# Start-up reordering: prompt normalisation split over two engines, parameter-row transpose moved, modulation and weight-load order changed

A Trainium2 kernel in raw Bass, reviewed for correctness before it was run.

## The reference

~~~python
import jax, jax.numpy as jnp
from jax import lax
import numpy as np
D_MODEL = 1024
BATCH = 1
SEQ = 512
DEPTH = 1
DEC_BATCH = 8
DEC_SEQ = 1
PAST_LEN = 2048
PAGE_SIZE = 128
ATT_HEADS = 8
ATT_HEAD_DIM = 64
ATT_WIDTH = ATT_HEADS * ATT_HEAD_DIM
MOBA_BLOCK = 256
MOBA_TOPK = 3
ATT_QUERY_CHUNK = 64
M_HEADS = 4
M_WIDTH = D_MODEL
M_V_DIM = M_WIDTH // M_HEADS
M_QK_DIM = M_V_DIM // 2
M_QK_WIDTH = M_HEADS * M_QK_DIM
M_CONV = 4
M_CHUNK = 64
NORM_EPS = 1e-6
NEG_SCORE = -1e30
COLUMN_WIDTHS = (ATT_WIDTH, ATT_WIDTH, ATT_WIDTH, ATT_WIDTH, 2 * M_QK_WIDTH, M_WIDTH, M_WIDTH, M_WIDTH,
                 2 * M_HEADS, D_MODEL, D_MODEL)
kernel_name = "moba_mlstm_gated_parallel_decoder_step"
F32 = jnp.float32
def rms_norm(x, g):
    xf = x.astype(F32)
    y = xf * lax.rsqrt(jnp.mean(xf * xf, axis=-1, keepdims=True) + NORM_EPS)
    return (y * g.astype(F32)).astype(x.dtype)
def split_columns(z):
    parts, start = [], 0
    for w in COLUMN_WIDTHS:
        parts.append(z[..., start:start + w])
        start += w
    return parts
def moba_rows(q, k_means, t, ksel):
    j = t // MOBA_BLOCK
    nb = k_means.shape[2]
    s = jnp.einsum('bhqd,bhnd->bhqn', q.astype(F32), k_means)
    past = jnp.arange(nb, dtype=jnp.int32)[None, :] < j[:, None]
    s = jnp.where(past, s, NEG_SCORE)
    _, idx = lax.top_k(s, ksel)
    own = jnp.broadcast_to(j[:, None], idx.shape[:-1] + (1,)).astype(idx.dtype)
    blocks = jnp.concatenate([idx, own], axis=-1)
    block_ok = jnp.concatenate([idx < j[:, None], jnp.ones(own.shape, bool)], axis=-1)
    pos = blocks[..., None] * MOBA_BLOCK + jnp.arange(MOBA_BLOCK, dtype=jnp.int32)
    valid = block_ok[..., None] & (pos <= t[:, None, None])
    shp = pos.shape[:3] + (-1,)
    return pos.reshape(shp), valid.reshape(shp)
def block_attend(q, k_rows, v_rows, valid):
    s = jnp.einsum('bhqd,bhqrd->bhqr', q, k_rows).astype(F32) * (ATT_HEAD_DIM ** -0.5)
    p = jax.nn.softmax(jnp.where(valid, s, NEG_SCORE), axis=-1)
    return jnp.einsum('bhqr,bhqrd->bhqd', p.astype(v_rows.dtype), v_rows)
def moba_prompt(q, k, v):
    B, S = q.shape[:2]
    qh, kh, vh = (t.transpose(0, 2, 1, 3) for t in (q, k, v))
    nb = -(-S // MOBA_BLOCK)
    pad = nb * MOBA_BLOCK - S
    k_means = jnp.pad(kh.astype(F32), ((0, 0), (0, 0), (0, pad), (0, 0)))
    k_means = k_means.reshape(B, ATT_HEADS, nb, MOBA_BLOCK, ATT_HEAD_DIM).sum(3) / MOBA_BLOCK
    ksel = min(MOBA_TOPK, max(nb - 1, 1))
    qc = ATT_QUERY_CHUNK if S % ATT_QUERY_CHUNK == 0 else S
    nqc = S // qc
    q_chunks = jnp.moveaxis(qh.reshape(B, ATT_HEADS, nqc, qc, ATT_HEAD_DIM), 2, 0)
    t_chunks = jnp.arange(S, dtype=jnp.int32).reshape(nqc, qc)
    gather = jax.vmap(jax.vmap(lambda src, idx: src[idx]))
    def body(inp):
        q_blk, t = inp
        pos, valid = moba_rows(q_blk, k_means, t, ksel)
        pos = jnp.clip(pos, 0, S - 1)
        return block_attend(q_blk, gather(kh, pos), gather(vh, pos), valid)
    out = lax.map(body, (q_chunks, t_chunks))
    out = jnp.moveaxis(out, 0, 2).reshape(B, ATT_HEADS, S, ATT_HEAD_DIM)
    return out.transpose(0, 2, 1, 3).reshape(B, S, ATT_WIDTH)
def rows_from_cache(pool, layer, new, page_table, pos):
    DB, Qn, H = new.shape[:3]
    P = page_table.shape[1] * PAGE_SIZE
    b_idx = jnp.arange(DB, dtype=jnp.int32)[:, None, None, None]
    h_idx = jnp.arange(H, dtype=jnp.int32)[None, :, None, None]
    pp = jnp.clip(pos, 0, P - 1)
    page = page_table[b_idx, pp // PAGE_SIZE]
    past = pool[layer, page, pp % PAGE_SIZE, h_idx]
    fresh = new[b_idx, jnp.clip(pos - P, 0, Qn - 1), h_idx]
    return jnp.where((pos < P)[..., None], past, fresh.astype(past.dtype))
def moba_sample(q, k, v, cache_k, cache_v, page_table, layer):
    DB, Qn = q.shape[:2]
    n_pages = page_table.shape[1]
    P = n_pages * PAGE_SIZE
    nb = -(-(P + Qn) // MOBA_BLOCK)
    ksel = min(MOBA_TOPK, max(nb - 1, 1))
    page_sums = cache_k[layer, page_table].astype(F32).sum(2)
    page_block = jnp.arange(n_pages, dtype=jnp.int32) * PAGE_SIZE // MOBA_BLOCK
    t = P + jnp.arange(Qn, dtype=jnp.int32)
    sums = (jax.ops.segment_sum(jnp.moveaxis(page_sums, 1, 0), page_block, num_segments=nb)
            + jax.ops.segment_sum(jnp.moveaxis(k.astype(F32), 1, 0), t // MOBA_BLOCK, num_segments=nb))
    k_means = jnp.transpose(sums / MOBA_BLOCK, (1, 2, 0, 3))
    qh = q.transpose(0, 2, 1, 3)
    pos, valid = moba_rows(qh, k_means, t, ksel)
    k_rows = rows_from_cache(cache_k, layer, k, page_table, pos)
    v_rows = rows_from_cache(cache_v, layer, v, page_table, pos)
    out = block_attend(qh, k_rows.astype(qh.dtype), v_rows, valid)
    return out.transpose(0, 2, 1, 3).reshape(DB, Qn, ATT_WIDTH).astype(q.dtype)
def mlstm_cell(q, k, v, i_pre, f_pre, C0, n0, m0):
    B, H, L = q.shape[:3]
    lc = M_CHUNK if L % M_CHUNK == 0 else L
    nc = L // lc
    def chunks(a):
        return jnp.moveaxis(a.reshape((B, H, nc, lc) + a.shape[3:]), 2, 0)
    causal = jnp.tril(jnp.ones((lc, lc), bool))
    logf = jax.nn.log_sigmoid(f_pre)
    def step(carry, inp):
        C, n, m = carry
        qc, kc, vc, ic, lfc = inp
        b = jnp.cumsum(lfc, axis=-1)
        d = jnp.where(causal, b[..., :, None] - b[..., None, :] + ic[..., None, :], -jnp.inf)
        inter = b + m[..., None]
        m_t = jnp.maximum(inter, d.max(-1))
        w = jnp.exp(d - m_t[..., None])
        a = jnp.exp(inter - m_t)
        s = jnp.einsum('bhtd,bhsd->bhts', qc, kc) * w
        num = a[..., None] * jnp.einsum('bhvd,bhtd->bhtv', C, qc) + jnp.einsum('bhts,bhsv->bhtv', s, vc)
        den = a * jnp.einsum('bhd,bhtd->bht', n, qc) + s.sum(-1)
        h = num / jnp.maximum(jnp.abs(den), jnp.exp(-m_t))[..., None]
        g = b[..., -1:] - b + ic
        m_new = jnp.maximum(b[..., -1] + m, g.max(-1))
        ws = jnp.exp(g - m_new[..., None])
        a_end = jnp.exp(b[..., -1] + m - m_new)
        C_new = a_end[..., None, None] * C + jnp.einsum('bhs,bhsv,bhsd->bhvd', ws, vc, kc)
        n_new = a_end[..., None] * n + jnp.einsum('bhs,bhsd->bhd', ws, kc)
        return (C_new, n_new, m_new), h
    (C, n, m), h = lax.scan(step, (C0, n0, m0),
                            (chunks(q), chunks(k), chunks(v), chunks(i_pre), chunks(logf)))
    h = jnp.moveaxis(h, 0, 2).reshape(B, H, L, M_V_DIM)
    return h, C, n, m
def mlstm_branch(qk_pre, v, o_pre, if_pre, conv_buf, C0, n0, m0, w_conv, b_conv, m_norm_g):
    B, L, ch = qk_pre.shape
    xp = jnp.concatenate([conv_buf.astype(qk_pre.dtype), qk_pre], axis=1)
    qk = lax.conv_general_dilated(xp, w_conv.astype(xp.dtype)[:, None, :], (1,), 'VALID',
                                  dimension_numbers=('NWC', 'WIO', 'NWC'), feature_group_count=ch)
    qk = jax.nn.silu(qk + b_conv.astype(qk.dtype))
    q, k = jnp.split(qk, 2, axis=-1)
    def to_heads(a, d):
        return a.reshape(B, L, M_HEADS, d).transpose(0, 2, 1, 3).astype(F32)
    qh = to_heads(q, M_QK_DIM)
    kh = to_heads(k, M_QK_DIM) * (M_QK_DIM ** -0.5)
    vh = to_heads(v, M_V_DIM)
    gates = if_pre.transpose(0, 2, 1)
    h, C, n, m = mlstm_cell(qh, kh, vh, gates[:, :M_HEADS], gates[:, M_HEADS:],
                            C0.astype(F32), n0.astype(F32), m0.astype(F32))
    h = h.transpose(0, 2, 1, 3)
    h = h * lax.rsqrt(jnp.mean(h * h, axis=-1, keepdims=True) + NORM_EPS)
    h = h * m_norm_g.astype(F32).reshape(M_HEADS, M_V_DIM)
    h = h.reshape(B, L, M_WIDTH) * jax.nn.sigmoid(o_pre.astype(F32))
    return h.astype(v.dtype), xp[:, -(M_CONV - 1):], C, n, m
def layer(x, c, attend, conv_buf, C0, n0, m0, w_ada, b_ada, norm_g, w_in, b_if, w_conv, b_conv,
          m_norm_g, w_att, w_mlstm, w_out):
    B, L, _ = x.shape
    mod = jax.nn.silu(c) @ w_ada + b_ada
    shift, scale, gate = jnp.split(mod, 3, axis=-1)
    h = rms_norm(x, norm_g) * (1 + scale[:, None]) + shift[:, None]
    aq, ak, av, az, mqk, mv, mo, mz, mif, ga, gm = split_columns(h @ w_in)
    def att_heads(a):
        return a.reshape(B, L, ATT_HEADS, ATT_HEAD_DIM)
    k_rows, v_rows = att_heads(ak), att_heads(av)
    ya = attend(att_heads(aq), k_rows, v_rows)
    ym, conv_new, C, n, m = mlstm_branch(mqk, mv, mo, mif.astype(F32) + b_if.astype(F32), conv_buf,
                                         C0, n0, m0, w_conv, b_conv, m_norm_g)
    ya = (ya * jax.nn.silu(az)) @ w_att
    ym = (ym * jax.nn.silu(mz)) @ w_mlstm
    u = jax.nn.sigmoid(ga) * ya + jax.nn.sigmoid(gm) * ym
    y = x + gate[:, None] * (u @ w_out)
    return y, k_rows, v_rows, C, n, m, conv_new
def setup_inputs(seed: int = 0) -> dict:
    key = jax.random.key(seed)
    ks = jax.random.split(key, 24)
    n_pages = PAST_LEN // PAGE_SIZE
    n_phys = (DEC_BATCH * n_pages * 5) // 4
    d_in = sum(COLUMN_WIDTHS)
    def nrm(k, shape, s=1.0):
        return s * jax.random.normal(k, shape, F32)
    page_table = jax.random.permutation(ks[0], n_phys)[:DEC_BATCH * n_pages]
    page_table = page_table.reshape(DEC_BATCH, n_pages).astype(jnp.int32)
    b_if = jnp.concatenate([nrm(ks[1], (DEPTH, M_HEADS), 0.1),
                            jnp.linspace(3.0, 6.0, M_HEADS, dtype=F32)[None] + nrm(ks[2], (DEPTH, M_HEADS), 0.1)],
                           axis=-1)
    return {
        "x_prompt": nrm(ks[3], (BATCH, SEQ, D_MODEL)),
        "x_sample": nrm(ks[4], (DEC_BATCH, DEC_SEQ, D_MODEL)),
        "cache_k": nrm(ks[5], (DEPTH, n_phys, PAGE_SIZE, ATT_HEADS, ATT_HEAD_DIM)),
        "cache_v": nrm(ks[6], (DEPTH, n_phys, PAGE_SIZE, ATT_HEADS, ATT_HEAD_DIM)),
        "state_C": nrm(ks[7], (DEPTH, DEC_BATCH, M_HEADS, M_V_DIM, M_QK_DIM)),
        "state_n": nrm(ks[8], (DEPTH, DEC_BATCH, M_HEADS, M_QK_DIM)),
        "state_m": nrm(ks[9], (DEPTH, DEC_BATCH, M_HEADS), 0.5),
        "state_conv": nrm(ks[10], (DEPTH, DEC_BATCH, M_CONV - 1, 2 * M_QK_WIDTH)),
        "page_table": page_table,
        "c_prompt": nrm(ks[11], (BATCH, D_MODEL)),
        "c_sample": nrm(ks[12], (DEC_BATCH, D_MODEL)),
        "w_ada": nrm(ks[13], (DEPTH, D_MODEL, 3 * D_MODEL), 0.5 * D_MODEL ** -0.5),
        "b_ada": nrm(ks[14], (DEPTH, 3 * D_MODEL), 0.02),
        "norm_g": 1.0 + nrm(ks[15], (DEPTH, D_MODEL), 0.05),
        "w_in": nrm(ks[16], (DEPTH, D_MODEL, d_in), D_MODEL ** -0.5),
        "b_if": b_if,
        "w_conv": nrm(ks[17], (DEPTH, M_CONV, 2 * M_QK_WIDTH), M_CONV ** -0.5),
        "b_conv": nrm(ks[18], (DEPTH, 2 * M_QK_WIDTH), 0.02),
        "m_norm_g": 1.0 + nrm(ks[19], (DEPTH, M_WIDTH), 0.05),
        "w_att": nrm(ks[20], (DEPTH, ATT_WIDTH, D_MODEL), ATT_WIDTH ** -0.5),
        "w_mlstm": nrm(ks[21], (DEPTH, M_WIDTH, D_MODEL), M_WIDTH ** -0.5),
        "w_out": nrm(ks[22], (DEPTH, D_MODEL, D_MODEL), D_MODEL ** -0.5),
        "final_g": 1.0 + nrm(ks[23], (D_MODEL,), 0.05),
    }
def reference(x_prompt, x_sample, cache_k, cache_v, state_C, state_n, state_m, state_conv, page_table,
              c_prompt, c_sample, w_ada, b_ada, norm_g, w_in, b_if, w_conv, b_conv, m_norm_g,
              w_att, w_mlstm, w_out, final_g):
    B = x_prompt.shape[0]
    xp, xs = x_prompt, x_sample
    outs_p, outs_s = [], []
    for l in range(DEPTH):
        w = (w_ada[l], b_ada[l], norm_g[l], w_in[l], b_if[l], w_conv[l], b_conv[l], m_norm_g[l],
             w_att[l], w_mlstm[l], w_out[l])
        conv0 = jnp.zeros((B, M_CONV - 1, 2 * M_QK_WIDTH), xp.dtype)
        C0 = jnp.zeros((B, M_HEADS, M_V_DIM, M_QK_DIM), F32)
        n0 = jnp.zeros((B, M_HEADS, M_QK_DIM), F32)
        m0 = jnp.zeros((B, M_HEADS), F32)
        xp, *st_p = layer(xp, c_prompt, moba_prompt, conv0, C0, n0, m0, *w)
        attend_s = lambda q, k, v, l=l: moba_sample(q, k, v, cache_k, cache_v, page_table, l)
        xs, *st_s = layer(xs, c_sample, attend_s, state_conv[l], state_C[l], state_n[l], state_m[l], *w)
        outs_p.append(st_p)
        outs_s.append(st_s)
    k_p, v_p, C_p, n_p, m_p, conv_p = [jnp.stack([o[i] for o in outs_p]) for i in range(6)]
    k_s, v_s, C_s, n_s, m_s, conv_s = [jnp.stack([o[i] for o in outs_s]) for i in range(6)]
    y_prompt = rms_norm(xp, final_g)
    y_sample = rms_norm(xs, final_g)
    return (y_prompt, y_sample, k_p, v_p, C_p, n_p, m_p, conv_p, k_s, v_s, C_s, n_s, m_s, conv_s)
_drawn_inputs = setup_inputs
def setup_inputs(seed=0):
    import zlib
    import numpy as np
    out = dict(_drawn_inputs(seed))
    spreads = {}
    factors = {'cache_k': 8.0, 'cache_v': 8.0, 'm_norm_g': 8.0}
    for name, (base, spread) in spreads.items():
        noise = np.random.default_rng([zlib.crc32(name.encode()), seed]).standard_normal(out[name].shape)
        drawn = base * np.exp(spread * noise) if base else spread * noise
        out[name] = __import__('jax').numpy.asarray(drawn.astype(out[name].dtype))
    for name, factor in factors.items():
        out[name] = (out[name] * factor).astype(out[name].dtype)
    return out
~~~

## The kernel before

This version passed the check below.

Parts that the change does not touch are left out, as marked.

~~~python
from contextlib import ExitStack
import concourse.bass as bass
from concourse import mybir
ALU = mybir.AluOpType
ACT = mybir.ActivationFunctionType
F32 = mybir.dt.float32
F32R = mybir.dt.float32r
I32 = mybir.dt.int32
AX = mybir.AxisListType.X
P = 128
D = 1024
KT = D // P
T = 512
TT = T // P
B = 8
NT = T + B
HALF = NT // 2
AH, DH = 8, 64
AW = AH * DH
PAIRS = AW // P
MH, MQ, MV = 4, 128, 256
PAGE, PAGES = 128, 16
NBLK = 8
TOPK = 3
EPS = 1e-6
NEG = -1e30
SCALE = DH ** -0.5
KSCALE = MQ ** -0.5
CQ, CK, CV, CZ = 0, 512, 1024, 1536
CMQK, CMV, CMO, CMZ = 2048, 3072, 4096, 5120
CIF, CGA, CGM = 6144, 6152, 7176
T_ATT, T_ML = 0, 16
T_GATE = T_ML + 32
T_WA = T_GATE + 16
T_WM = T_WA + 8
T_OUT = T_WM + 8
T_ALL = T_OUT + 8
STEP_PAGES = 4
KV_SLOTS = 4
V_G, V_MG, V_BC, V_WC, V_BA = 0, 8, 16, 24, 56
V_ROWS = V_BA + 24
# ... lines 42 to 54 left out
def decoder_step(nc, I, O):
# ... lines 56 to 68 left out
    with ExitStack() as ctx:
        names = set()
        def sb(name, shape, dt=F32):
            return ctx.enter_context(nc.sbuf_tensor("sb_" + name, shape, dt))
        def sem(name):
            assert name not in names
            names.add(name)
            return ctx.enter_context(nc.semaphore(name))
        ps = ctx.enter_context(nc.psum_tensor("ps", [P, 8, 512], F32))
# ... lines 78 to 100 left out
        with nc.sbuf_tensor("sb_gated", [P, 6240], F32) as gated:
# ... lines 102 to 111 left out
        with nc.sbuf_tensor("sb_arenaA", [P, 10240], F32) as arenaA:
# ... lines 113 to 122 left out
        with nc.sbuf_tensor("sb_kqr", [B, 2304], F32R) as kqr:
# ... lines 124 to 127 left out
        with nc.sbuf_tensor("sb_arenaB", [P, 11904], F32) as arenaB:
# ... lines 129 to 188 left out
        ss = sb("ss", [P, 5])
        rstd = sb("rstd", [P, 5])
        G = sb("G", [P, 5, 2 * MH])
        gf = sb("gf", [P, 5, MH])
# ... lines 193 to 201 left out
        MR = sb("MR", [MH, T])
# ... lines 203 to 254 left out
        pool_mult = sem("pool_mult")
        consts, ss_set, c_silu, c_T, v_col = (
            sem(n) for n in ("consts", "ss_set", "c_silu", "c_T", "v_col"))
        ada_used, ada_ev, t_mod, mod_rdy, x_sq, x_var, x_std, x_nrm = (
            sem(n) for n in ("ada_used", "ada_ev", "t_mod", "mod_rdy", "x_sq", "x_var", "x_std", "x_nrm"))
        t_x, xT_act, xT_dve = (sem(n) for n in ("t_x", "xT_act", "xT_dve"))
        h_dve, h_hi, h_lo, qp_ev, q_mm, q_ev, if_hi, if_lo = (
            sem(n) for n in ("h_dve", "h_hi", "h_lo", "qp_ev", "q_mm", "q_ev", "if_hi", "if_lo"))
# ... lines 263 to 288 left out
        ADA_COLS = (1024, 1536, 0, 512, None, 2048, 2560)
        W_Q = 4
        block = ctx.enter_context(nc.Block())
        @block.sync
        def _(sp):
# ... lines 294 to 302 left out
                else:
                    sp.wait_ge(pair_free[s % 4 // 2], 2 * h + s // 4)
                step(pages_v, s, 32 * h + 4 * s)
            def step(pages, s, first):
                for i in range(STEP_PAGES):
                    number = sp.value_load(ptab[0:1, bass.ds(first + i, 1)], min_val=0, max_val=n_phys - 1)
                    sp.dma_start(page[:, s % 4, i * AW:(i + 1) * AW],
                                 pages[:, bass.ds(number, 1), :].rearrange("t o n -> t (o n)")
                                 ).then_inc(ld_page[s % 4], 16)
            sp.dma_start(cN[0:B, :], I["c_sample"]).then_inc(ld_c, 16)
            sp.dma_start(cN[B:B + 1, :], I["c_prompt"]).then_inc(ld_c, 16)
            sp.dma_start(xt, x_p.rearrange("(j p) d -> p j d", p=P)).then_inc(ld_x, 16)
            sp.dma_start(xsN, x_s).then_inc(ld_x, 16)
            def ada_block(i):
                if i >= 2:
                    sp.wait_ge(ada_used, i - 1)
                src = w_in[:, :, CQ:CQ + AW] if i == W_Q else w_ada[:, :, ADA_COLS[i]:ADA_COLS[i] + 512]
                sp.dma_start(ada[:, i % 2], src).then_inc(ld_ada[i % 2], 16)
            ada_block(0)
            ada_block(1)
            sp.dma_start(ptab[:, :], I["page_table"].rearrange("b n -> (b n)").rearrange("(o n) -> o n", o=1)
                         ).then_inc(ld_small, 16)
            sp.dma_start(bif[:, :], I["b_if"][0:1].broadcast_to([P, 2 * MH])).then_inc(ld_small, 16)
            sp.dma_start(wif[:, :, :], w_in[:, :, CIF:CIF + 2 * MH]).then_inc(ld_small, 16)
            sp.dma_start(m0[:, :], I["state_m"][0]).then_inc(ld_small, 16)
            sp.dma_start(stC, I["state_conv"][0].rearrange("b j d -> (b j) d")).then_inc(ld_st, 16)
            ada_block(2)
            ada_block(3)
            for j in range(4):
                tile(j, T_ATT + j, w_in[:, :, (CQ, CK, CV, CZ)[j]:(CQ, CK, CV, CZ)[j] + P])
                if j >= 1:
                    ada_block(3 + j)
            sp.wait_ge(ld_small, 64)
            def att_tile(j, t):
                return w_in[:, :, bass.ds(t * P + (CQ, CK, CV, CZ)[j], P)]
            def ml_tile(j, h):
                col, by = ((CMQK, MQ), (CMQK + MH * MQ, MQ), (CMV, MV), (CMV + P, MV), (CMO, MV), (CMO + P, MV),
                           (CMZ, MV), (CMZ + P, MV))[j]
                return w_in[:, :, bass.ds(h * by + col, P)]
            def gate_tile(j, t):
                return w_in[:, :, bass.ds(t * 2 * P + (j // 2) * P + (CGA, CGM)[j % 2], P)]
            def four(w):
                return lambda j, t: w[:, :, bass.ds(t * 4 * P + j * P, P)]
            sp.wait_ge(ada_used, 7)
            def attention(t, following, tt_):
                n = T_ATT + 4 * t + 4
                tile(0, n, following(0, tt_))
                tile(1, n + 1, following(1, tt_))
                for s in range(8):
                    if s in (2, 4):
                        tile(1 + s // 2, n + 1 + s // 2, following(1 + s // 2, tt_))
                    key_pages(s, t)
            with sp.Fori(0, PAIRS - 1) as t:
                attention(t, att_tile, t + 1)
            attention(PAIRS - 1, ml_tile, 0)
            sp.wait_ge(qbc_mm, 2 * PAIRS)
            sp.dma_start(qsN[:, :], I["state_n"][0].rearrange("b h d -> b (h d)")).then_inc(ld_n, 16)
            def mlstm(h, following, hh):
                n = T_ML + 8 * h + 4
# ... lines 362 to 410 left out
        def _(pe):
            mm = nc.tensor.matmul
            tr = nc.tensor.transpose
            def ztile(j, n, xH, xL, ks=KT, part_ready=None):
                pe.wait_ge(lo_done, 2 * n + 9)
                pe.wait_ge(z_free, n + 1)
                s = j % 2
                for k in range(ks):
                    if k == ks // 2:
                        last.then_inc(z_half, 1)
                        pe.wait_ge(lo_done, 2 * n + 10)
                    if part_ready:
                        pe.wait_ge(part_ready, 2 + k + (part_ready is u_lo))
                    for w, xs_ in ((wH, (xH, xL)), (wL, (xH,))):
                        for x in xs_:
                            for a in range(2):
                                last = mm(ps[:, 2 * s + a, 0:HALF], w[:, s, k, :], x[:, k, a * HALF:(a + 1) * HALF],
                                          start=(k == 0 and w is wH and x is xH), stop=(k == ks - 1 and w is wL))
                last.then_inc(z_done, 1)
            pe.sem_inc(z_done, 2)
            pe.sem_inc(z_half, 2)
            pe.wait_ge(consts, 1)
            pe.wait_ge(c_silu, 1)
            for k in range(KT):
                last = tr(ps[:, 4, 9 * k:9 * k + 9], cN[:, k * P:(k + 1) * P], ident[0:9, 0:9])
            last.then_inc(t_x, 1)
            pe.wait_ge(c_T, 1)
            def modulation(i, bank):
                pe.wait_ge(ld_ada[i % 2], 16 * (i // 2 + 1))
                for k in range(KT):
                    g = k % 4
                    last = mm(ps[32 * g:32 * g + 32, bank, :], (hS if i == W_Q else cT)[:, k, :], ada[:, i % 2, k, :],
                              start=(k < 4), stop=(k >= 4))
                last.then_inc(ada_used, 1)
            def mod_turn(count, slot, bank, col):
                pe.wait_ge(ada_ev, count)
                for j in range(4):
                    last = mm(ps[:, bank, col + 9 * j:col + 9 * j + 9], modp[:, slot, j * P:(j + 1) * P], groupsum[:, :],
                              start=True, stop=True)
                last.then_inc(t_mod, 1)
            pe.wait_ge(consts, 2)
            modulation(0, 0)
            pe.wait_ge(ld_vec, 80)
            tr(ps[:, 5, 0:V_ROWS], vrow, ident[0:V_ROWS, 0:V_ROWS]).then_inc(t_x, 1)
            pe.wait_ge(v_col, 1)
            pe.wait_ge(x_nrm, 1)
            for k in range(KT):
                if k >= 4:
                    pe.wait_ge((xT_act, xT_dve)[k % 2], k // 2 - 1)
                for j in range(TT):
                    last = tr(ps[:, 4 + k % 4, j * P:(j + 1) * P], xt[:, j, k * P:(k + 1) * P], ident[:, :])
                last.then_inc(t_x, 1)
            pe.wait_ge(xT_act, 3)
            for k in range(KT):
                last = tr(ps[:, 4, B * k:B * k + B], xsN[:, k * P:(k + 1) * P], ident[0:B, 0:B])
            last.then_inc(t_x, 1)
            pe.wait_ge(ld_st, 16)
            pe.wait_ge(xT_act, 4)
            for k in range(KT):
                last = tr(ps[:, 6, 24 * k:24 * k + 24], stC[:, k * P:(k + 1) * P], ident[0:24, 0:24])
            last.then_inc(t_x, 1)
            mod_turn(1, 0, 2, 0)
            modulation(1, 1)
            mod_turn(2, 1, 2, 36)
            modulation(2, 0)
            mod_turn(3, 0, 3, 0)
            modulation(3, 1)
            mod_turn(4, 1, 3, 36)
            def gate_logits():
                pe.wait_ge(if_lo, 1)
                pe.wait_ge(xT_dve, 5)
                for k in range(KT):
                    for x in (hH, hL):
                        for bank, cols in ((4, slice(0, T // 2)), (5, slice(T // 2, NT))):
                            last = mm(ps[0:4 * MH, bank, 0:cols.stop - cols.start], wif2[:, k, :], x[:, k, cols],
                                      start=(k == 0 and x is hH), stop=(k == KT - 1 and x is hL))
                last.then_inc(gt_mm, 1)
            def qk(e, t):
                r = slice(DH * e, DH * e + DH)
                if e == 1:
                    pe.wait_ge(pt4_ev, 2 * t + 2)
                for q, b, c in (((2, 5, 0), (0, 5, 384), (1, 6, 0), (3, 4, 0)),
                                ((3, 4, 0), (2, 5, 0), (0, 5, 384), (1, 6, 0)))[e]:
                    if e == 0 and b == 4:
                        pe.wait_ge(qbc_rdy, 2 * t + 1)
                    if e == 1 and q == 2:
                        pe.wait_ge(pt_ev, 2 * t + 2)
                    last = mm(ps[:, b, c:c + (q + 1) * P], qT[r, q * P:(q + 1) * P], kT[r, 0:(q + 1) * P],
                              start=True, stop=True)
                last.then_inc(qk_done, 1)
            def ptrans(e):
                for k, b, c in ((0, 4, 0), (1, 5, 0), (3, 5, 384), (2, 6, 0)):
                    for q in range(k, TT):
                        last = tr(ps[:, b, c + (q - k) * P:c + (q - k + 1) * P], prA[:, e, q, k * P:(k + 1) * P],
                                  ident[:, :])
                last.then_inc(pt_mm, 1)
            def pv(e):
# ... lines 508 to 515 left out
            def attention(t, before):
# ... lines 517 to 521 left out
                else:
                    gate_logits()
                    modulation(W_Q, 7)
                ztile(1, n + 1, hH, hL)
                if not before:
# ... lines 527 to 529 left out
                    pe.wait_ge(gt_ev, 1)
                    modulation(5, 5)
                    pe.wait_ge(consts, 3)
                    pe.wait_ge(q_ev, 1)
# ... lines 534 to 537 left out
                    last.then_inc(g_mm, 1)
                    modulation(6, 4)
                    pe.wait_ge(g_dve, 3)
                    for j in range(TT):
# ... lines 542 to 545 left out
                    last.then_inc(g_pe, 1)
                    mod_turn(5, 1, 6, 0)
                    mod_turn(6, 0, 6, 36)
                    pe.wait_ge(q_lo, 1)
                    pe.wait_ge(mod_rdy, 3)
# ... lines 551 to 556 left out
                if not before:
                    pe.wait_ge(g_dve, 4)
                    for j in range(TT):
                        last = tr(ps[0:MH, 7, j * P:(j + 1) * P], ec[:, j, :], ident[:, :])
                    last.then_inc(g_pe, 1)
                ztile(2, n + 2, hH, hL)
                if not before:
                    pe.wait_ge(g_dve, 5)
                    for j in range(TT):
                        last = tr(ps[:, 7, MH * j:MH * j + MH], MR[:, j * P:(j + 1) * P], ident[0:MH, 0:MH])
                    last.then_inc(g_pe, 1)
                    pe.wait_ge(g_dve, 6)
                pe.wait_ge(ya_done, t + 1)
                for j in range(TT):
                    last = tr(ps[:, 7, j * P:(j + 1) * P], kT[:, j * P:(j + 1) * P], ident[:, :])
                last.then_inc(kn_mm, 1)
                ztile(3, n + 3, hH, hL)
                pe.wait_ge(kn_ev, t + 1)
                pe.wait_ge(z_free, n + 5)
                for j in range(TT):
                    last = tr(ps[:, 7, j * P:(j + 1) * P], vT[:, j * P:(j + 1) * P], ident[:, :])
                last.then_inc(vn_mm, 1)
                pe.wait_ge(pnorm, 2 * t + 1)
# ... lines 580 to 599 left out
            def mlstm(h, first):
# ... lines 601 to 615 left out
                if first:
                    pe.wait_ge(sel_dve, 4)
                    tr(ps[0:B * AH, 7, 0:P], mxA[:, :], ident[:, :]).then_inc(sel_pe, 1)
                    pe.wait_ge(sel_dve, 5)
                    mm(ps[:, 7, 128:192], ones[0:B * AH, :], dg64[:, :], start=True, stop=True).then_inc(sel_pe, 1)
# ... lines 621 to 626 left out
                for u in range(2):
                    if u == 1:
                        pe.wait_ge(vt_ev, 2 * h + 1)
                    for j in range(TT):
                        last = tr(ps[:, 7, j * P:(j + 1) * P], mvT[:, u, j * P:(j + 1) * P], ident[:, :])
                    last.then_inc(vt_mm, 1)
                    if not first:
# ... lines 634 to 642 left out
                for j in range(TT):
                    last = tr(ps[:, 6, j * P:(j + 1) * P], qkc[:, 1, j * P:(j + 1) * P], ident[:, :])
                last.then_inc(kt_mm, 1)
                pe.wait_ge(vt_ev, 2 * h + 2)
# ... lines 647 to 672 left out
                for u in range(2):
                    for j in range(TT):
                        last = tr(ps[:, 4 + u, j * P:(j + 1) * P], hn[:, j, u * P:(u + 1) * P], ident[:, :])
                last.then_inc(ht_mm, 1)
            ztile(0, T_ML, hH, hL)
# ... lines 678 to 688 left out
            for a in range(2):
                for t in range(PAIRS):
                    last = tr(ps[0:B, 5 + a, t * P:(t + 1) * P], qkvS[:, 1 + a, t, :], ident[:, :])
            last.then_inc(sel_pe, 1)
            ztile(3, T_ML + 3, hH, hL)
# ... lines 694 to 713 left out
            for k in range(KT):
                last = tr(ps[0:11, 4 + k // 4, (k % 4) * P:(k % 4 + 1) * P], preS[:, k, :], ident[:, :])
            last.then_inc(sam_pe, 1)
            ztile(2, T_GATE + 2, hH, hL)
            pe.wait_ge(sam_dve, 3)
            pe.wait_ge(sam_act, 2)
            for k in range(KT):
                last = tr(ps[0:B, 4 + k // 4, (k % 4) * P:(k % 4 + 1) * P], cvS[:, (k + 4) % KT, :], ident[:, :])
            last.then_inc(sam_pe, 1)
            ztile(3, T_GATE + 3, hH, hL)
# ... lines 724 to 761 left out
            def out_turn(s, j):
                pe.wait_ge(ot_rdy, j + 1)
                pe.wait_ge(y_acc, j + 1)
                for i in range(TT):
                    tr(ps[:, 4 + 2 * s, i * P:(i + 1) * P], oT[:, s, i * P:(i + 1) * P], ident[:, :])
                tr(ps[0:B, 5 + 2 * s, 0:P], oT[:, s, T:NT], ident[:, :]).then_inc(ot_mm, 1)
            ztile(0, T_OUT, uH, uL, part_ready=u_lo)
            ztile(1, T_OUT + 1, uH, uL)
# ... lines 770 to 776 left out
        def _(act):
            chain = Chain(act, act_chain)
            f = nc.scalar.activation
            def high(j, n, quad, ks=KT, after_short=False):
                act.wait_ge(ld_w[j % 4], 16 * (quad + 1))
                for half, used in ((0, z_done if after_short else z_half), (1, z_done)):
                    part = slice(half * ks // 2, (half + 1) * ks // 2)
                    act.wait_ge(used, n + 1)
                    f(wH[:, j % 2, part], wraw[:, j % 4, part], ACT.Copy).then_inc(hi_done, 1)
            def leave(j, n, *dests):
# ... lines 787 to 789 left out
                ins.then_inc(z_free, 1)
            act.sem_inc(z_free, 2)
            act.sem_inc(pt_ev, 1)
            act.sem_inc(pt4_ev, 1)
            act.sem_inc(hn_ev, 1)
            act.sem_inc(c_ev, 1)
            act.sem_inc(st_k, 16)
            act.sem_inc(st_v, 16)
            for e in range(2):
                act.sem_inc(st_C[e], 16)
            act.sem_inc(st_c, 32)
            for row, name in ((V_G, "norm_g"), (V_MG, "m_norm_g"), (V_BC, "b_conv"), (V_WC, "w_conv"),
                              (V_BA, "b_ada")):
                src = I[name][0:1] if name != "w_conv" else I[name][0]
                n = (src.shape[0] * src.shape[1]) // P
                act.dma_start(vrow[row:row + n, :], src.rearrange("a (r n) -> (a r) n", n=P)).then_inc(ld_vec, 16)
            act.wait_ge(ld_c, 32)
            f(cN, cN, ACT.Silu).then_inc(c_silu, 1)
            def ada_leave(i, bank, turned_):
                act.wait_ge(ada_used, i + 1)
                if turned_:
                    act.wait_ge(t_mod, turned_)
                return f(modp[:, i % 2, :], ps[:, bank, :], ACT.Copy)
            act.wait_ge(ld_x, 32)
            act.wait_ge(ss_set, 1)
            for j in range(TT):
                chain(f(sqj, xt[:, j, :], ACT.Square, accum_out=ss[:, j:j + 1]))
            f(sqj[0:B, :], xsN, ACT.Square, accum_out=ss[0:B, 4:5]).then_inc(x_sq, 1)
            act.wait_ge(x_var, 1)
            f(ss[:, :], rstd[:, :], ACT.Sqrt).then_inc(x_std, 1)
            ada_leave(0, 0, 0).then_inc(ada_ev, 1)
            for k in range(0, KT, 2):
                act.wait_ge(t_x, k + 3)
                f(xT[:, k, :], ps[:, 4 + k % 4, :], ACT.Copy).then_inc(xT_act, 1)
            act.wait_ge(t_x, KT + 4)
            f(stT[:, :, :].rearrange("p k n -> p (k n)"), ps[:, 6, 0:192], ACT.Copy).then_inc(st_ev, 1)
            ada_leave(1, 1, 0).then_inc(ada_ev, 1)
            act.wait_ge(ld_small, 64)
            f(wif2[:, :, 0:2 * MH], wif[:, :, :], ACT.Copy).then_inc(if_hi, 1)
            ada_leave(2, 0, 1).then_inc(ada_ev, 1)
            high(0, 0, 0)
            ada_leave(3, 1, 2).then_inc(ada_ev, 1)
            high(1, 1, 0)
            act.wait_ge(h_dve, 1)
            f(hH[:, :, T:NT], hS[:, :, 0:B], ACT.Copy).then_inc(h_hi, 1)
            for k in range(KT):
                if k % 2 == 0:
                    act.wait_ge(h_dve, 2 + k // 2)
                else:
                    act.wait_ge(mod_rdy, 2)
                    act.wait_ge(xT_dve, 4)
                    chain(f(xT[:, k, :], xT[:, k, :], ACT.Identity, scale=hscale[:, k, B:B + 1], bias=modT[:, k, B:B + 1]))
                f(hH[:, k, 0:T], xT[:, k, :], ACT.Copy).then_inc(h_hi, 1)
            def gate_rows():
                act.wait_ge(gt_mm, 1)
                f(halves(gT[:, 0:T]), ps[0:4 * MH, 4:6, 0:T // 2], ACT.Copy)
                f(gT[:, T:NT], ps[0:4 * MH, 5, T // 2:T // 2 + B], ACT.Copy).then_inc(gt_ev, 1)
            def sample_queries():
                act.wait_ge(q_mm, 1)
                f(qsr[:, 0:AW], ps[0:B, 6, :], ACT.Copy)
                f(qsN[:, :], ps[0:B, 6, :], ACT.Copy).then_inc(q_ev, 1)
            def gate_logs():
                act.wait_ge(g_dve, 2)
                chain(f(gf[:, :, :], gf[:, :, :], ACT.Exp))
                f(gf[:, :, :], gf[:, :, :], ACT.Ln, bias=1.0).then_inc(g_act, 1)
            def gate_exps():
                act.wait_ge(g_dve, 6)
                f(em[:, :, :], mt[:, :, :], ACT.Exp, scale=-1.0).then_inc(g_act, 1)
                act.wait_ge(g_dve, 7)
                f(aw[:, :, :], aw[:, :, :], ACT.Exp)
                f(gs[:, 2, :], gs[:, 1, :], ACT.Exp, scale=-1.0).then_inc(g_act, 1)
                act.dma_start(O["m_s"][0], gs[:, 1, :]).then_inc(st_misc, 16)
                act.dma_start(O["m_p"][0], mt[P - 1:P, TT - 1, :]).then_inc(st_misc, 16)
            def rows_out(dst, t):
                return dst.rearrange("o b (j p) h d -> p (o b j) (h d)", p=P)[:, :, bass.ds(t * P, P)]
            def weights(e, t):
                act.wait_ge(smx, 2 * t + e + 1)
                for q, b, c in ((3, 4, 0), (2, 5, 0), (0, 5, 384), (1, 6, 0)):
                    last = f(prA[:, e, q, 0:(q + 1) * P], ps[:, b, c:c + (q + 1) * P], ACT.Exp,
                             bias=nmx[:, e, q:q + 1], scale=SCALE, accum_out=rsum[:, e, q:q + 1])
                last.then_inc(sexp, 1)
            def normalise(e, t):
                act.wait_ge(rinv_rdy, 2 * t + e + 1)
                for q in range(TT):
                    last = f(prA[:, e, q, 0:(q + 1) * P], prA[:, e, q, 0:(q + 1) * P], ACT.Copy,
                             scale=rinv[:, e, q:q + 1])
                last.then_inc(pnorm, 1)
            def turned(e, t):
# ... lines 878 to 889 left out
            def attention(t, before):
                n, quad = T_ATT + 4 * t, t
                if before:
                    normalise(1, t - 1)
                high(2, n + 2, quad)
                leave(0, n, (qT, ACT.Copy))
                if before:
                    turned(1, t - 1)
                else:
                    gate_rows()
                    ada_leave(W_Q, 7, 3).then_inc(qp_ev, 1)
                    sample_queries()
                    ada_leave(5, 5, 4).then_inc(ada_ev, 1)
                    gate_logs()
                    ada_leave(6, 4, 4).then_inc(ada_ev, 1)
                leave(1, n + 1, (kT, ACT.Copy))
                copy_out(0, t, before)
                high(3, n + 3, quad)
                weights(0, t)
                leave(0, n + 2, (vT, ACT.Copy))
# ... lines 910 to 914 left out
                normalise(0, t)
                high(0, n + 4, quad + 1)
                if not before:
                    gate_exps()
# ... lines 919 to 925 left out
                leave(1, n + 3, (yaT[:, bass.ds(t, 1), :].rearrange("p o n -> p (o n)"), ACT.Silu))
                high(1, n + 5, quad + 1)
                weights(1, t)
            attention(0, False)
            with act.Fori(0, PAIRS - 1) as t:
                attention(t + 1, True)
            normalise(1, PAIRS - 1)
            high(2, T_ML + 2, T_ML // 4)
            leave(0, T_ML, (pre[:, 0, 3:3 + NT], ACT.Copy))
            turned(1, PAIRS - 1)
            high(3, T_ML + 3, T_ML // 4)
            leave(1, T_ML + 1, (pre[:, 1, 3:3 + NT], ACT.Copy))
            high(0, T_ML + 4, T_ML // 4 + 1)
            leave(0, T_ML + 2, (mvT[:, 0, :], ACT.Copy))
            act.wait_ge(sel_pe, 2)
# ... lines 941 to 945 left out
            act.dma_start(O["v_s"].rearrange("o b q h d -> (o b q) (h d)"), ksN[:, 1, :]).then_inc(st_misc, 16)
            high(1, T_ML + 5, T_ML // 4 + 1)
            leave(1, T_ML + 3, (mvT[:, 1, :], ACT.Copy))
            act.wait_ge(ya_done, 1 + PAIRS)
            act.wait_ge(st_k, 16 * (1 + PAIRS))
            act.wait_ge(st_v, 16 * (1 + PAIRS))
            for e in range(2):
                act.wait_ge(cv_rdy, e + 1)
                f(qkc[:, e, :], cacc[:, e, :], ACT.Silu).then_inc(sg_rdy, 1)
            high(2, T_ML + 6, T_ML // 4 + 1)
            leave(0, T_ML + 4, (go[:, 0, :], ACT.Sigmoid))
            high(3, T_ML + 7, T_ML // 4 + 1)
            leave(1, T_ML + 5, (go[:, 1, :], ACT.Sigmoid))
            def choice_weights():
                act.wait_ge(sel_dve, 6)
                f(score, score, ACT.Exp, scale=SCALE)
                f(selfp[:, :, :], selfp[:, :, :], ACT.Exp, scale=SCALE).then_inc(sel_act, 1)
            def sums_leave(h, bank):
                act.wait_ge(ys_mm, h)
                f(yaS[:, :, bass.ds(2 * h - 2, 2)].rearrange("p c e -> p e c"),
                  ps[:, bank, 0:2 * PAIRS].rearrange("p (e c) -> p e c", e=2), ACT.Copy).then_inc(ys_ev, 1)
            def decays(h, first):
                act.wait_ge(mb_mm, h + 1)
                for k in range(TT):
                    last = f(wt[:, k, 0:T - k * P], ps[:, 7, k * P:T], ACT.Exp, bias=ec[:, k, bass.ds(h, 1)], scale=-1.0)
                last.then_inc(w_exp, 1)
                if first:
# ... lines 973 to 975 left out
            def mlstm(h, first):
# ... lines 977 to 979 left out
                else:
                    high(2, n + 2, quad)
                    leave(0, n, (pre[:, 0, 3:3 + NT], ACT.Copy))
                    high(3, n + 3, quad)
                    leave(1, n + 1, (pre[:, 1, 3:3 + NT], ACT.Copy))
                    decays(h, False)
                    for e in range(2):
                        act.wait_ge(cv_rdy, 2 * h + e + 1)
                        f(qkc[:, e, :], cacc[:, e, :], ACT.Silu).then_inc(sg_rdy, 1)
                    high(0, n + 4, quad + 1)
                    leave(0, n + 2, (mvT[:, 0, :], ACT.Copy))
                    high(1, n + 5, quad + 1)
                    leave(1, n + 3, (mvT[:, 1, :], ACT.Copy))
                for u in range(2):
# ... lines 994 to 996 left out
                    if first:
                        if u == 1:
                            high(0, n + 8, quad + 2)
                            leave(0, n + 6, (gz[:, 0, :], ACT.Silu))
                    else:
# ... lines 1002 to 1114 left out
            act.wait_ge(y_var, 1)
            f(rstd[:, :], ss[:, :], ACT.Sqrt).then_inc(y_std, 1)
            act.wait_ge(y_gain, KT + 1)
            for i, j in enumerate((1, 3)):
                f(yN[:, j, :], yN[:, j, :], ACT.Copy, scale=ss[:, j:j + 1]).then_inc(y_act, 1)
                act.wait_ge(y_act, i + 1)
                act.dma_start(y_rows[:, j, :], yN[:, j, :]).then_inc(st_y2, 16)
# ... lines 1122 to 1127 left out
        def _(pool):
            chain = Chain(pool, pool_chain)
            tt = nc.gpsimd.tensor_tensor
            def fill(ap, value, pattern, mult, op, other, base=0):
                chain(nc.gpsimd.memset(ap, value))
                return nc.gpsimd.affine_select(out=ap, in_=ap, compare_op=op, fill=other, base=base, pattern=pattern,
                                               channel_multiplier=mult)
            def low(j, n, ks=KT):
                for half in range(2):
                    part = slice(half * ks // 2, (half + 1) * ks // 2)
# ... lines 1138 to 1143 left out
            pool.sem_inc(u_lo, 2)
            fill(ident[:, :], 0.0, [[-1, P]], 1, ALU.not_equal, 1.0).then_inc(consts, 1)
            nc.gpsimd.memset(cT, 0.0)
            chain(nc.gpsimd.memset(groupsum[:, :], 0.0))
# ... lines 1148 to 1287 left out
                    low((j + 2) % 4, n + j + 2)
                    pool.wait_ge(u_hi, 4 * t + j + 1)
                    c = bass.ds(4 * t + j, 1)
                    tt(uL[:, c, :], sgm[:, c, :], uH[:, c, :].bitcast(F32), ALU.subtract).then_inc(u_lo, 1)
            pool.wait_ge(ld_xo, 48)
            for j in range(8):
                if j < 6:
                    low(j + 2, T_OUT + j + 2)
                if j >= 1:
                    gained(j - 1)
            gained(KT - 1)
        @block.vector
        def _(dve):
            chain = Chain(dve, dve_chain)
            v = nc.vector
            tt = v.tensor_tensor
            def over(ap, n):
                return ap.unsqueeze(len(ap.shape)).broadcast_to(list(ap.shape) + [n])
            dve.sem_inc(ya_done, 1)
            dve.sem_inc(ym_done, 1)
            dve.sem_inc(c_used, 2)
            dve.sem_inc(kq_used, 2)
            dve.sem_inc(y_acc, 2)
            v.memset(ss[:, :], 1.0).then_inc(ss_set, 1)
            dve.wait_ge(t_x, 1)
            dve.wait_ge(consts, 2)
            v.tensor_copy(cT[:, :, 0:9], ps[:, 4, 0:9 * KT].rearrange("p (k n) -> p k n", k=KT)).then_inc(c_T, 1)
            dve.wait_ge(t_x, 2)
            v.tensor_copy(vcol[:, :], ps[:, 5, 0:V_ROWS]).then_inc(v_col, 1)
            dve.wait_ge(x_sq, 1)
            v.tensor_scalar(rstd[:, :], ss[:, :], 1.0 / D, EPS, ALU.mult, ALU.add).then_inc(x_var, 1)
            dve.wait_ge(x_std, 1)
            chain(v.reciprocal(rstd[:, :], ss[:, :]))
            for j in range(TT):
                v.tensor_scalar(xt[:, j, :], xt[:, j, :], rstd[:, j:j + 1], None, ALU.mult)
            v.tensor_scalar(xsN, xsN, rstd[0:B, 4:5], None, ALU.mult).then_inc(x_nrm, 1)
            for k in range(1, KT, 2):
                dve.wait_ge(t_x, k + 3)
                v.tensor_copy(xT[:, k, :], ps[:, 4 + k % 4, :]).then_inc(xT_dve, 1)
            dve.wait_ge(t_x, KT + 3)
            v.tensor_copy(xsT.rearrange("p k n -> p (k n)"), ps[:, 4, 0:B * KT]).then_inc(xT_dve, 1)
            def bias_added(part, bank):
                return tt(modT[:, part, :], ps[:, bank, 0:72].rearrange("p (k n) -> p k n", n=9),
                          over(vcol[:, V_BA + part.start:V_BA + part.stop], 9), ALU.add)
            dve.wait_ge(t_mod, 2)
            chain(bias_added(slice(8, 16), 2))
            v.scalar_tensor_tensor(hscale[:, :, :], modT[:, 8:16, :], 1.0, over(vcol[:, V_G:V_G + KT], 9),
                                   ALU.add, ALU.mult).then_inc(mod_rdy, 1)
            dve.wait_ge(mod_rdy, 1)
            dve.wait_ge(xT_dve, 5)
            chain(tt(hS[:, :, 0:B], xsT, hscale[:, :, 0:B], ALU.mult))
            dve.wait_ge(t_mod, 4)
            bias_added(slice(0, 8), 3).then_inc(mod_rdy, 1)
            dve.wait_ge(mod_rdy, 2)
            tt(hS[:, :, 0:B], hS[:, :, 0:B], modT[:, 0:KT, 0:B], ALU.add).then_inc(h_dve, 1)
            def prompt_part(k):
                dve.wait_ge(xT_act, k // 2 + 1)
                v.tensor_scalar(xT[:, k, :], xT[:, k, :], hscale[:, k, B:B + 1], modT[:, k, B:B + 1], ALU.mult, ALU.add)\
                    .then_inc(h_dve, 1)
            def low_part(k):
                dve.wait_ge(h_hi, k + 2)
                tt(hL[:, k, 0:T], xT[:, k, :], hH[:, k, 0:T].bitcast(F32), ALU.subtract).then_inc(h_lo, 1)
            prompt_part(0)
            dve.wait_ge(h_hi, 1)
            tt(hL[:, :, T:NT], hS[:, :, 0:B], hH[:, :, T:NT].bitcast(F32), ALU.subtract).then_inc(h_lo, 1)
            for k in range(0, KT, 2):
                if k + 2 < KT:
# ... lines 1355 to 1464 left out
            def convolve(e, h):
                dve.wait_ge(z_free, T_ML + 8 * h + 3 + e)
                acc = cacc[:, e, :]
                def tap(j):
                    return vcol[:, bass.ds(h + (V_WC + KT * j + MH * e), 1)]
                chain(v.tensor_scalar(acc, pre[:, e, 0:T], tap(0), vcol[:, bass.ds(h + (V_BC + MH * e), 1)],
                                      ALU.mult, ALU.add))
                for j in range(1, 4):
# ... lines 1473 to 1484 left out
            dve.wait_ge(sel_dve, 1)
            dve.sem_inc(sel_dve, 1)
            dve.wait_ge(st_k, 16 * (1 + PAIRS))
            dve.wait_ge(st_v, 16 * (1 + PAIRS))
# ... lines 1489 to 1519 left out
            chain(v.tensor_reduce(mx64[:, :], ps[0:B * AH, 7, 0:P], AX, ALU.max))
            v.tensor_scalar(dg64[:, :], ident[0:B * AH, 0:B * AH], mx64[:, 0:1], None, ALU.mult).then_inc(sel_dve, 1)
            dve.wait_ge(sel_pe, 6)
            chain(tt(mx3, ps[:, 7, 128:192].rearrange("p (b h) -> p b h", b=B), selfp[:, :, :], ALU.max))
# ... lines 1524 to 1618 left out
            for j in range(3):
                chain(tt(cvT[:, :, :], st3[:, :, :, j], over(vcol[:, V_WC + j * KT:V_WC + (j + 1) * KT], B), ALU.mult))
                chain(tt(cvS[:, :, :], cvS[:, :, :], cvT[:, :, :], ALU.add))
            tt(cvS[:, :, :], cvS[:, :, :], over(vcol[:, V_BC:V_BC + KT], B), ALU.add).then_inc(sam_dve, 1)
            value_pair(6, MH - 1, False)
            dve.wait_ge(sam_act, 1)
# ... lines 1625 to 1735 left out
            chain(v.tensor_reduce(rstd[:, :], ssq.rearrange("p c j -> p j c"), AX, ALU.add))
            v.tensor_scalar(ss[:, :], rstd[:, :], 1.0 / D, EPS, ALU.mult, ALU.add).then_inc(y_var, 1)
            dve.wait_ge(y_std, 1)
            v.reciprocal(ss[:, :], rstd[:, :]).then_inc(y_gain, 1)
            dve.wait_ge(y_gain, KT + 1)
            for j in (0, 2):
                v.tensor_scalar(yN[:, j, :], yN[:, j, :], ss[:, j:j + 1], None, ALU.mult).then_inc(y_rdy, 1)
            v.tensor_scalar(ysN, ysN, ss[0:B, 4:5], None, ALU.mult).then_inc(y_rdy, 1)
_INS = ["x_prompt", "x_sample", "cache_k", "cache_v", "state_C", "state_n", "state_m", "state_conv",
        "page_table", "c_prompt", "c_sample", "w_ada", "b_ada", "norm_g", "w_in", "b_if", "w_conv",
        "b_conv", "m_norm_g", "w_att", "w_mlstm", "w_out", "final_g"]
_OUTS = [("y_p", (1, T, D)), ("y_s", (B, 1, D)),
# ... lines 1748 to 1753 left out
def kernel(**inputs):
# ... lines 1755 to 1759 left out
    for name in _INS:
        a = np.ascontiguousarray(inputs[name])
        arrays["in_" + name] = a
        ins[name] = nc.dram_tensor("in_" + name, a.shape, mybir.dt.from_np(a.dtype), kind="ExternalInput").ap()
    for name, shape in _OUTS:
        outs[name] = nc.dram_tensor("out_" + name, shape, F32, kind="ExternalOutput").ap()
# ... lines 1766 to 1769 left out
~~~

## The change

The change shortens the start-up phase. The RMS scaling of the four prompt row tiles is split between ScalarE and VectorE, and the prompt transposes no longer wait for the small parameter vectors. The second modulation product runs between the two halves of the prompt transposes. The first weight tiles are loaded and rounded before the fourth modulation block is needed.

~~~diff
--- before.py
+++ after.py
@@ -326,13 +326,13 @@
             sp.dma_start(wif[:, :, :], w_in[:, :, CIF:CIF + 2 * MH]).then_inc(ld_small, 16)
             sp.dma_start(m0[:, :], I["state_m"][0]).then_inc(ld_small, 16)
             sp.dma_start(stC, I["state_conv"][0].rearrange("b j d -> (b j) d")).then_inc(ld_st, 16)
             ada_block(2)
-            ada_block(3)
             for j in range(4):
                 tile(j, T_ATT + j, w_in[:, :, (CQ, CK, CV, CZ)[j]:(CQ, CK, CV, CZ)[j] + P])
                 if j >= 1:
-                    ada_block(3 + j)
+                    ada_block(2 + j)
+            ada_block(6)
             sp.wait_ge(ld_small, 64)
             def att_tile(j, t):
                 return w_in[:, :, bass.ds(t * P + (CQ, CK, CV, CZ)[j], P)]
             def ml_tile(j, h):
@@ -447,33 +447,36 @@
                 for j in range(4):
                     last = mm(ps[:, bank, col + 9 * j:col + 9 * j + 9], modp[:, slot, j * P:(j + 1) * P], groupsum[:, :],
                               start=True, stop=True)
                 last.then_inc(t_mod, 1)
+            def prompt_turn(ks):
+                for k in ks:
+                    if k >= 4:
+                        pe.wait_ge((xT_act, xT_dve)[k % 2], k // 2 - 1)
+                    for j in range(TT):
+                        last = tr(ps[:, 4 + k % 4, j * P:(j + 1) * P], xt[:, j, k * P:(k + 1) * P], ident[:, :])
+                    last.then_inc(t_x, 1)
             pe.wait_ge(consts, 2)
             modulation(0, 0)
+            pe.wait_ge(x_nrm, 2)
+            prompt_turn(range(4))
+            modulation(1, 1)
+            prompt_turn(range(4, KT))
             pe.wait_ge(ld_vec, 80)
-            tr(ps[:, 5, 0:V_ROWS], vrow, ident[0:V_ROWS, 0:V_ROWS]).then_inc(t_x, 1)
-            pe.wait_ge(v_col, 1)
-            pe.wait_ge(x_nrm, 1)
-            for k in range(KT):
-                if k >= 4:
-                    pe.wait_ge((xT_act, xT_dve)[k % 2], k // 2 - 1)
-                for j in range(TT):
-                    last = tr(ps[:, 4 + k % 4, j * P:(j + 1) * P], xt[:, j, k * P:(k + 1) * P], ident[:, :])
-                last.then_inc(t_x, 1)
+            tr(ps[:, 3, P:P + V_ROWS], vrow, ident[0:V_ROWS, 0:V_ROWS]).then_inc(t_x, 1)
             pe.wait_ge(xT_act, 3)
             for k in range(KT):
                 last = tr(ps[:, 4, B * k:B * k + B], xsN[:, k * P:(k + 1) * P], ident[0:B, 0:B])
             last.then_inc(t_x, 1)
+            mod_turn(1, 0, 2, 0)
+            mod_turn(2, 1, 2, 36)
             pe.wait_ge(ld_st, 16)
             pe.wait_ge(xT_act, 4)
             for k in range(KT):
                 last = tr(ps[:, 6, 24 * k:24 * k + 24], stC[:, k * P:(k + 1) * P], ident[0:24, 0:24])
             last.then_inc(t_x, 1)
-            mod_turn(1, 0, 2, 0)
-            modulation(1, 1)
-            mod_turn(2, 1, 2, 36)
             modulation(2, 0)
+            pe.wait_ge(v_col, 1)
             mod_turn(3, 0, 3, 0)
             modulation(3, 1)
             mod_turn(4, 1, 3, 36)
             def gate_logits():
@@ -816,21 +819,26 @@
                 chain(f(sqj, xt[:, j, :], ACT.Square, accum_out=ss[:, j:j + 1]))
             f(sqj[0:B, :], xsN, ACT.Square, accum_out=ss[0:B, 4:5]).then_inc(x_sq, 1)
             act.wait_ge(x_var, 1)
             f(ss[:, :], rstd[:, :], ACT.Sqrt).then_inc(x_std, 1)
+            act.wait_ge(x_var, 2)
+            for j in (1, 3):
+                last = f(xt[:, j, :], xt[:, j, :], ACT.Copy, scale=rstd[:, j:j + 1])
+            last.then_inc(x_nrm, 1)
             ada_leave(0, 0, 0).then_inc(ada_ev, 1)
             for k in range(0, KT, 2):
-                act.wait_ge(t_x, k + 3)
+                act.wait_ge(t_x, k + 2)
                 f(xT[:, k, :], ps[:, 4 + k % 4, :], ACT.Copy).then_inc(xT_act, 1)
+                if k == 2:
+                    ada_leave(1, 1, 0).then_inc(ada_ev, 1)
             act.wait_ge(t_x, KT + 4)
             f(stT[:, :, :].rearrange("p k n -> p (k n)"), ps[:, 6, 0:192], ACT.Copy).then_inc(st_ev, 1)
-            ada_leave(1, 1, 0).then_inc(ada_ev, 1)
             act.wait_ge(ld_small, 64)
             f(wif2[:, :, 0:2 * MH], wif[:, :, :], ACT.Copy).then_inc(if_hi, 1)
             ada_leave(2, 0, 1).then_inc(ada_ev, 1)
             high(0, 0, 0)
+            high(1, 1, 0)
             ada_leave(3, 1, 2).then_inc(ada_ev, 1)
-            high(1, 1, 0)
             act.wait_ge(h_dve, 1)
             f(hH[:, :, T:NT], hS[:, :, 0:B], ACT.Copy).then_inc(h_hi, 1)
             for k in range(KT):
                 if k % 2 == 0:
@@ -1311,20 +1319,21 @@
             v.memset(ss[:, :], 1.0).then_inc(ss_set, 1)
             dve.wait_ge(t_x, 1)
             dve.wait_ge(consts, 2)
             v.tensor_copy(cT[:, :, 0:9], ps[:, 4, 0:9 * KT].rearrange("p (k n) -> p k n", k=KT)).then_inc(c_T, 1)
-            dve.wait_ge(t_x, 2)
-            v.tensor_copy(vcol[:, :], ps[:, 5, 0:V_ROWS]).then_inc(v_col, 1)
             dve.wait_ge(x_sq, 1)
             v.tensor_scalar(rstd[:, :], ss[:, :], 1.0 / D, EPS, ALU.mult, ALU.add).then_inc(x_var, 1)
             dve.wait_ge(x_std, 1)
             chain(v.reciprocal(rstd[:, :], ss[:, :]))
-            for j in range(TT):
+            dve.sem_inc(x_var, 1)
+            for j in (0, 2):
                 v.tensor_scalar(xt[:, j, :], xt[:, j, :], rstd[:, j:j + 1], None, ALU.mult)
             v.tensor_scalar(xsN, xsN, rstd[0:B, 4:5], None, ALU.mult).then_inc(x_nrm, 1)
             for k in range(1, KT, 2):
-                dve.wait_ge(t_x, k + 3)
+                dve.wait_ge(t_x, k + 2)
                 v.tensor_copy(xT[:, k, :], ps[:, 4 + k % 4, :]).then_inc(xT_dve, 1)
+            dve.wait_ge(t_x, KT + 2)
+            v.tensor_copy(vcol[:, :], ps[:, 3, P:P + V_ROWS]).then_inc(v_col, 1)
             dve.wait_ge(t_x, KT + 3)
             v.tensor_copy(xsT.rearrange("p k n -> p (k n)"), ps[:, 4, 0:B * KT]).then_inc(xT_dve, 1)
             def bias_added(part, bank):
                 return tt(modT[:, part, :], ps[:, bank, 0:72].rearrange("p (k n) -> p k n", n=9),
~~~

## The check

The check is the build for the chip, then a run in the instruction-level simulator with its race detector on. The run must end, and the outputs must be finite and agree with the reference within bounds. The ways it can end:

A. it passes
B. a data race: two accesses to the same memory (SBUF, PSUM or DRAM) that nothing orders, a PSUM bank conflict among them
C. a semaphore race: a wait that different increments can meet, or an increment or clear that is not ordered with a wait and can change what the wait sees
D. deadlock or hang: instructions wait on each other for ever, whether the build finds the cycle, the simulator stops, or the run times out
E. NaN or inf turns up in an output or on the way
F. wrong values: finite, but they differ from the reference by more than the check allows
G. a read of memory that was never written or still holds another tile's data, or an access out of bounds
H. the build refuses the kernel: no space, an operand or instruction that the hardware rules do not allow, or a check of the builder such as low-precision accumulation
I. the chip stops the program with an error

## The review, before the run

**Least trusted: `vcol` on VectorE.** The copy `v.tensor_copy(vcol[:, :], ps[:, 3, P:P + V_ROWS]).then_inc(v_col, 1)` now sits after the xT copies. The first reader of `vcol` is `chain(bias_added(slice(8, 16), 2))` on the same engine. Between the two there is only `wait_ge(t_x, KT + 3)`, the xsT copy and `wait_ge(t_mod, 2)`.

- Before the change, PE ran `pe.wait_ge(v_col, 1)` ahead of the prompt transposes. VectorE then waited for `t_x` of 4 and more, so its own write was ordered ahead of its read through PE.
- Now PE waits for `v_col` only after `modulation(2, 0)`, while `t_mod` reaches 2 at `mod_turn(2, 1, 2, 36)`, which is earlier.
- Reaching `t_mod` 2 needs `ada_ev` 2, `xT_act` 3, `xT_dve` 2 and `t_x` 11. None of these follows completion of the `vcol` copy.
- VectorE never waits for `v_col` itself. Its `wait_ge(xT_dve, 5)` comes after `bias_added`, too late to help.

The Trainium skill's VectorE page says the DRAIN between operations does not make a same-engine read-after-write safe. This kernel treats it that way: it uses `chain(...)` after the reciprocal and waits on its own `mod_rdy` and `xT_dve`. The intervening xsT copy makes a stale value unlikely in time, but it is not a semaphore edge. A detector that follows semaphores should report this pair.

**`t_x` counts.** The new sequence is 1 for cN, 2 to 9 for prompt k = 0 to 7, 10 for vrow, 11 for xsN and 12 for stC. The waits `k + 2`, `KT + 2`, `KT + 3` and `KT + 4` match.

**PSUM banks 4 to 7.** k = 4 waits `xT_act` 1, k = 5 `xT_dve` 1, k = 6 `xT_act` 2 and k = 7 `xT_dve` 2. xsN in bank 4 waits `xT_act` 3 and stC in bank 6 waits `xT_act` 4. The first use of bank 4 is released by `c_T`. Safe.

**Bank 3.** The vrow transpose fills columns 128 to 207. PE writes nothing else there until `mod_turn(3, 0, 3, 0)`, which follows `pe.wait_ge(v_col, 1)`. Safe for PSUM, though this wait does not protect the VectorE reader above.

**Banks 0 and 1, and `modp`.** `modulation(2, 0)` follows `ada_ev` 1 and `modulation(3, 1)` follows `ada_ev` 2. Slots 0 and 1 are rewritten after `t_mod` 1 and 2. Safe.

**Normalisation split.** The reciprocal is chained before `dve.sem_inc(x_var, 1)`, so ScalarE's `wait_ge(x_var, 2)` sees a finished `rstd`. ScalarE writes row tiles 1 and 3, VectorE writes 0, 2 and xsN. Each engine adds one to `x_nrm`, and PE needs both with `wait_ge(x_nrm, 2)`. The squares that read `xt` finish before `x_sq`. No ambiguous wait.

**Numerics.** `ACT.Copy` with a per-partition scale is already used for `prA` and `yN`. Values are unaffected.

**Deadlock.** SP order is block 2, tiles 0 and 1, block 3, tile 2, block 4, tile 3, block 5, block 6. Block i waits for `ada_used` i − 1, and PE reaches each count without a later block. ScalarE's `high(0)` and `high(1)` need only tiles 0 and 1, which precede block 3. The initial `z_half` and `z_done` of 2 let both pass. No cycle.

**Memory reuse.** Tile 0 used to follow `ada_used` 2, after all start-up transposes. It now follows `ada_used` 1. If `wraw` shared bytes with `xt`, `xsN` or `stC`, that would be a second race. Likewise vrow is now read after `xT` is written. The allocations are not shown. The later `sp.wait_ge(ada_used, 7)` before page loads suggests that `page` overlays `ada`, and nothing shown suggests that `wraw` is overlaid.

Chances: A 0.22, B 0.67, C 0.03, D 0.02, E 0.01, F 0.02, G 0.02, H 0.01, I 0.00.

Forecast: B

## The result

The version failed with a data race.

~~~text
RaceCondition: Single-core race (core 0)
READ(sb_vcol) without proper synchronization with prior op WRITE(sb_vcol) which is DVE instruction #12, but this READ is only synchronized with DVE instructions through #9.
Prior Instruction I-8258 : DVE TensorCopy wait:S[t_x]>=10 out=[dt.float32@sb_vcol_set:[[80, 128], [1, 80]]] in=[dt.float32@ps_set+1664:[[4096, 128], [1, 80]]]  update:S[v_col]++1
Current Instruction I-8262 : DVE TensorTensor wait:S[t_mod]>=2 out=[dt.float32@sb_modT_set+72:[[216, 128], [1, 72]]] in=[dt.float32@ps_set+1024:[[4096, 128], [1, 72]], dt.float32@sb_vcol_set+64:[[80, 128], [1, 8], [0, 9]]] op=AluOpType.add  update:S[dve_chain]++1
~~~

## The repair

A later version passed the same check. Against the failing version:

~~~diff
--- before.py
+++ after.py
@@ -1332,18 +1332,19 @@
                 dve.wait_ge(t_x, k + 2)
                 v.tensor_copy(xT[:, k, :], ps[:, 4 + k % 4, :]).then_inc(xT_dve, 1)
             dve.wait_ge(t_x, KT + 2)
             v.tensor_copy(vcol[:, :], ps[:, 3, P:P + V_ROWS]).then_inc(v_col, 1)
             dve.wait_ge(t_x, KT + 3)
             v.tensor_copy(xsT.rearrange("p k n -> p (k n)"), ps[:, 4, 0:B * KT]).then_inc(xT_dve, 1)
             def bias_added(part, bank):
                 return tt(modT[:, part, :], ps[:, bank, 0:72].rearrange("p (k n) -> p k n", n=9),
                           over(vcol[:, V_BA + part.start:V_BA + part.stop], 9), ALU.add)
+            dve.wait_ge(v_col, 1)
             dve.wait_ge(t_mod, 2)
             chain(bias_added(slice(8, 16), 2))
             v.scalar_tensor_tensor(hscale[:, :, :], modT[:, 8:16, :], 1.0, over(vcol[:, V_G:V_G + KT], 9),
                                    ALU.add, ALU.mult).then_inc(mod_rdy, 1)
             dve.wait_ge(mod_rdy, 1)
             dve.wait_ge(xT_dve, 5)
             chain(tt(hS[:, :, 0:B], xsT, hscale[:, :, 0:B], ALU.mult))
             dve.wait_ge(t_mod, 4)
             bias_added(slice(0, 8), 3).then_inc(mod_rdy, 1)
~~~

## Why

**The two accesses.** The writer is VectorE's `v.tensor_copy(vcol[:, :], ps[:, 3, P:P + V_ROWS]).then_inc(v_col, 1)`. Its source offset in the message, `ps_set+1664`, is 3·512 + 128, the new place of the transposed parameter rows. The reader is `chain(bias_added(slice(8, 16), 2))`, also on VectorE. It reads `vcol` from column `V_BA + 8` = 64, which the message prints as `sb_vcol_set+64`, and bank 2, printed as `ps_set+1024`.

**The numbers.** Counting VectorE's data instructions from 1, and leaving out waits and `sem_inc`, gives:

- #1 is the `ss` memset, #2 the `cT` copy, #3 the variance and #4 the reciprocal.
- #5 and #6 scale row tiles 0 and 2 of `xt`, and #7 scales `xsN`.
- #8 to #11 are the xT copies for k = 1, 3, 5 and 7.
- #12 is the `vcol` copy and #13 the xsT copy.
- #14 is the failing read.

The writer is therefore #12, as the tool says.

The "through #9" is the k = 3 copy, which raises `xT_dve` to 2. PE waits for that value in `prompt_turn`, at k = 7: `pe.wait_ge((xT_act, xT_dve)[k % 2], k // 2 - 1)` with 7 // 2 − 1 = 2. It is the last VectorE result PE waits for before `mod_turn(2, 1, 2, 36)` raises `t_mod` to 2. VectorE already gets that knowledge back through its `t_x` wait of 9, and `dve.wait_ge(t_mod, 2)` adds nothing to it, so at the read it knows that #9 is complete and nothing later.

**Why the earlier version held.** There PE executed `pe.wait_ge(v_col, 1)` before the prompt transposes. VectorE's next wait on `t_x`, for 4, was met by a transpose after that wait. The `vcol` write was thus ordered, through PE, ahead of every VectorE read that follows that `t_x` wait, `bias_added` among them. The change moved the copy after the xT copies and moved PE's `v_col` wait to after `modulation(2, 0)`. That point lies after the `mod_turn` that releases the reader, so the round trip no longer covers it.

**The repair.** One line is added: `dve.wait_ge(v_col, 1)` ahead of `dve.wait_ge(t_mod, 2)`. The only increment of `v_col` shown is the one on the copy, so the wait passes only once that copy has completed. It cures the missing order rather than hiding the report. It also covers the `hscale` instruction, which reads `vcol` after the same wait. It closes no cycle: the copy precedes the wait in VectorE's queue and itself waits for `t_x` 10, which PE gives before it waits for `v_col`.

The repair leaves everything else alone: the split normalisation, the `t_x` renumbering, the new bank 3 columns, the modulation order and the SP load order. That version passed, so the check found no fault in those.

**Not settled.** The failing run shows the missing order, not whether any output value would have been wrong. Moving the existing `dve.wait_ge(xT_dve, 5)` ahead of the read might also have sufficed, since it covers #13; not run.

## On a chip

Harm is possible but not shown. The Trainium skill's VectorE page ("VectorE: DVE Perf Modes") reports stale same-engine reads after a write when no semaphore stands between two consecutive instructions, and says that one intervening VectorE operation removed them in the cases measured. Here the xsT copy and two PE-driven waits lie between, so a stale `vcol` is unlikely on timing, yet the code itself does not guarantee the order.

## The review in hindsight

The review was right in letter and in place. The deciding step was to ask what `t_mod` 2 implies: it "needs `ada_ev` 2, `xT_act` 3, `xT_dve` 2 and `t_x` 11", and none of these follows the `vcol` copy. The tool's "through #9" is that `xT_dve` 2. Comparing where `pe.wait_ge(v_col, 1)` stood before and after the change showed how the old order had been carried through another engine.

Its two side suspicions, bytes shared by `wraw` and `vrow` being read after `xT` is written, were left open and marked as resting on allocations not shown. The repaired version keeps both orders and passed, so neither was a fault under this check.

## What to carry to other kernels

When a wait on one engine is moved, list every pair it ordered, including a write and a read that both sit on another engine and were ordered only by the round trip. For each reader, write down which producer counts its own waits imply, directly and through the engines that signal it, and compare them with the writer's place in the queue. On VectorE, program order is not a fence between a write and a later read. A wait on the writer's own semaphore in front of the first reader cured this case.
